# A change to a kernel

A Trainium2 kernel in raw Bass. Each change is traced through the code before it is run; then its result is given, and at the end why.

## The inputs

From the reference program:

~~~python
D_MODEL = 1024
BATCH = 1
SEQ = 256
DEPTH = 2
CHUNK = 64
N_MIXERS = 2
N_LAYERS_A = (DEPTH + 1) // 2
N_LAYERS_B = DEPTH // 2
SGU_BLOCK = 128
SGU_WIDTH = 2 * D_MODEL
SGU_GROUPS = 16
SGU_GROUP_DIM = SGU_WIDTH // SGU_GROUPS
RWKV_HEAD_DIM = 64
RWKV_HEADS = D_MODEL // RWKV_HEAD_DIM
DECAY_LORA = 64
AAA_LORA = 64
MV_LORA = 32
GATE_LORA = 128
FFN_HIDDEN = 4 * D_MODEL
RMS_EPS = 1e-6
LN_EPS = 1e-5
GN_EPS = 64e-5
DEPTH_2 = 1
ATTN_HEADS = 8
HEAD_DIM = 64
ATTN_WIDTH = ATTN_HEADS * HEAD_DIM
Q_BLOCK = 128
POOL_WINDOWS = (2, 4, 8, 16)
POOL_GROUPS = len(POOL_WINDOWS)
POOL_WIDTH = D_MODEL - ATTN_WIDTH
POOL_GROUP_DIM = POOL_WIDTH // POOL_GROUPS
IN_WIDTH = 3 * ATTN_WIDTH + ATTN_HEADS + POOL_WIDTH
N_EXPERT_GROUPS = 4
EXPERTS_PER_GROUP = 8
TOP_K_EXPERT = 2
D_EXPERT = 256
N_MOD = 6
EPS = 1e-6
NEG_INF = -1e30
FGATE_BIAS_INIT = 3.0
_drawn_inputs = setup_inputs
def setup_inputs(seed=0):
    out = dict(first_inputs(seed))
    for name, value in second_inputs(seed + 1).items():
        if name != "x":
            out[name + "_2"] = value
    return out
def setup_inputs(seed=0):
    import zlib
    import numpy as np
    out = dict(_drawn_inputs(seed))
    spreads = {}
    factors = {'sgu_b_in': 4.034,
     'sgu_ln_g': 3.485,
     'sgu_ln_b': 6.029,
     'rwkv_w_lora_a': 8.0,
     'rwkv_w_lora_b': 8.0,
     'rwkv_a0': 3.892,
     'rwkv_k_k': 4.035,
     'rwkv_k_a': 3.482,
     'rwkv_ln_g': 4.721,
     'rwkv_ln_b': 7.67,
     'norm_mix_g_2': 8.0,
     'norm_ffn_g_2': 4.723,
     'norm_final_g_2': 8.534,
     'b_fgate_2': 37.508,
     'pool_scale_2': 2.828,
     'b_router_group_2': 8.0,
     'b_router_expert_2': 8.0}
    for name, (base, spread) in spreads.items():
        noise = np.random.default_rng([zlib.crc32(name.encode()), seed]).standard_normal(out[name].shape)
        drawn = base * np.exp(spread * noise) if base else spread * noise
        out[name] = __import__('jax').numpy.asarray(drawn.astype(out[name].dtype))
    for name, factor in factors.items():
        out[name] = (out[name] * factor).astype(out[name].dtype)
    return out
~~~

## The kernel

This version passes the check below. Parts that the changes do not touch are left out, as marked.

~~~python
from contextlib import ExitStack
import numpy as np
import concourse.bass as bass
from concourse import mybir
F32 = mybir.dt.float32
F32R = mybir.dt.float32r
ALU = mybir.AluOpType
ACT = mybir.ActivationFunctionType
AX = mybir.AxisListType
P = 128
SEQ, D = 256, 1024
TT = SEQ // P
# ... lines 13 to 28 left out
EXPERTS = NG * NE
DE = 256
NMOD = 6
CAP = 32
FOUR = 4
QUAD = FOUR * CAP
EXTRA = 16
STEPS, EXTRA_STEPS = EXPERTS // FOUR, EXTRA // FOUR
# ... lines 37 to 41 left out
SLOT = 2048
# ... lines 43 to 97 left out
def attention_constants():
    t, s = np.arange(P)[:, None], np.arange(P)[None, :]
    diag = np.where(s <= t, 0.0, NEG)
# ... lines 101 to 120 left out
def build(nc, a, out):
    with ExitStack() as ctx:
        sems = {}
        def sem(name):
            if name not in sems:
                sems[name] = ctx.enter_context(nc.semaphore(name))
            return sems[name]
        where = [(nc.sbuf_base + 31) // 32 * 32]
        def sb(name, cols, dt=F32, at=None):
            offset = where[0] if at is None else at
            t = nc.alloc_sbuf_tensor_at(name, [P, cols], dt, offset=offset)
            if at is None:
                where[0] = offset + (4 * cols + 31) // 32 * 32
            return t
        raw = [sb(f"raw{i}", SLOT) for i in range(RING)]
        whi = [sb(f"whi{i}", SLOT, F32R) for i in range(RING)]
        wlo = [sb(f"wlo{i}", SLOT, F32R) for i in range(RING)]
        X = sb("X", TT * D)
        arena_at = where[0]
        arena = sb("arena", 11 * SLOT + SLOT // 2)
        cst_at = where[0]
        cst = sb("cst", NCST)
        col = sb("col", NCOL)
        small = sb("small", 640)
        diag = sb("diag", SEQ)
        zeros_bf = nc.alloc_sbuf_tensor_at("zeros_bf", [P, P], mybir.dt.bfloat16, offset=where[0])
        where[0] += 2 * P
        zeros, zero_cols = zeros_bf[:, :], zeros_bf[:, 0:1].to_broadcast([P, 512])
        assert where[0] <= nc.sbuf_usable_end, where[0]
        Xv = X[:, :].rearrange("p (t d) -> p t d", t=TT)
        def slot(i, n=1):
            return arena[:, i * SLOT:(i + n) * SLOT]
        def slot_r(name, i, cols, skip=0):
            return sb(name, cols, F32R, at=arena_at + 4 * (i * SLOT + skip))
# ... lines 155 to 176 left out
        Hh = slot_r("Hh", 2, SLOT)
        Hl = slot_r("Hl", 3, SLOT)
# ... lines 179 to 181 left out
        Ch = slot_r("Ch", 5, SLOT)
        Cl = slot_r("Cl", 6, SLOT)
        ChT, ClT = tiles(Ch[:, :]), tiles(Cl[:, :])
        Fh = slot_r("Fh", 0, 1024)
        Fl = slot_r("Fl", 0, 1024, 1024)
        r_h, r_xx, r_xs = tiles(slot(0)), tiles(slot(1)), tiles(slot(4))
        r_la = slot(8).rearrange("p (k n) -> p k n", k=KT)
        r_la_past = slot(9).rearrange("p (k n) -> p k n", k=KT)
        one_less = small[:, 64:96]
        r_lb = arena[:, 11 * SLOT:11 * SLOT + D]
        r_mid = slot(10)[:, 0:SEQ]
        r_sg, r_cum, r_a = tiles(slot(5)), tiles(slot(6)), tiles(slot(7))
        r_k, r_kk, r_r = tiles(slot(9)), tiles(slot(10)), tiles(slot(8))
        r_squares, r_prod = tiles(slot(8)), tiles(slot(8))
        r_headrows = arena[0:HEADS, 11 * SLOT:11 * SLOT + D]
        r_norm = small[0:HEADS, 128:384]
        r_v = tiles(slot(0), TT)
        r_at, r_rt, r_kt, r_bt = tiles(slot(5)), tiles(slot(7)), tiles(slot(9)), tiles(slot(10))
        def heads(i):
            return slot(i).rearrange("p (t h s) -> p t h s", t=TT, h=HEADS)
        r_M, r_Y, r_Aak, r_Ark, r_Arb = heads(1), heads(2), heads(3), heads(4), heads(6)
        r_btm, r_ktm = heads(8), heads(10)
        r_PS = arena[:, SLOT:9 * SLOT].rearrange("p (w t h s) -> p t h w s", w=2, t=4 * TT, h=HEADS)
        r_Arbb = arena[:, 6 * SLOT:10 * SLOT].rearrange("p (w t h s) -> p t h w s", w=2, t=2 * TT, h=HEADS)
        r_GT = slot(3).rearrange("p (c j s) -> p c j s", c=NCH, j=KT)
        r_yn, r_gT = tiles(slot(2), TT), tiles(slot(9))
        r_Z = arena[:, 11 * SLOT:11 * SLOT + D].rearrange("p (b j v) -> p b j v", b=2, j=KT)
        r_gb = arena[:, 11 * SLOT:11 * SLOT + D]
        MASKED = {"Arb": (r_Arb, "incl_upper", 8), "Aak": (r_Aak, "strict_upper", 16), "Ark": (r_Ark, "incl_upper", 16)}
        MATRIX_STEPS = [("M", 0, 0), ("B", 0, 2), ("M", 1, 6), ("B", 1, 0), ("K", 0, 4), ("K", 1, 0)]
        r_art = arena[:, 5 * SLOT:9 * SLOT].rearrange("p (w j n) -> p w j n", w=2, n=SEQ)[:, :, 0:KT, :]
        r_Aark = arena[:, 3 * SLOT:5 * SLOT].rearrange("p (w t h s) -> p t h w s", w=2, t=TT, h=HEADS)
        def quarter(q):
            return slice(8 * (q % 2) + q // 2, 8 * (q % 2) + 8, 2)
        NR = NG + EXPERTS
        W_SMALL = KT * AH + KT * NR + PG * P
        B_SMALL = AH + NR
        s_w = slot(1)[:, 0:W_SMALL]
        s_b = slot(1)[:, W_SMALL:W_SMALL + B_SMALL]
        s_c = slot(1)[:, W_SMALL + B_SMALL:W_SMALL + B_SMALL + ATTC]
        wf_both = sb("wf", 2 * KT * FR, F32R, at=cst_at + 4 * CST["strict_lower"])
        wf = [wf_both[:, KT * FR * n:KT * FR * (n + 1)] for n in range(2)]
        w_f = s_w[:, 0:KT * AH].rearrange("p (k n) -> p k n", k=KT).unsqueeze(2).to_broadcast([P, KT, 2, AH])
        def wf_part(n, odd):
            rows = wf[n].rearrange("p (k m) -> p k m", k=KT)[:, :, ODD * odd:ODD * odd + 2 * AH]
            return rows.rearrange("p k (two n) -> p k two n", two=2)
        w_r = s_w[:, KT * AH:KT * (AH + NR)].rearrange("p (k n) -> p k n", k=KT)
        w_pool = s_w[:, KT * (AH + NR):].rearrange("p (g n) -> p g n", g=PG)
        causal = s_c[:, 0:3 * P]
        cum = s_c[:, 3 * P:3 * P + TT * SEQ].rearrange("p (t n) -> p t n", t=TT)
        f_cols = s_c[:, 3 * P + TT * SEQ:]
        cact = scr[:, 8:16]
        modcol = scr[:, 16:64]
        gain2 = scr[:, 64:80]
        macc = slot(5, 3)
        ADA = ((0, 1), (3, 4), (2, 5))
        def modulation_rows(section):
            at = [s_ for pair in ADA for s_ in pair].index(section)
            return macc[:, D * at:D * (at + 1)]
        gates = slot(10).rearrange("p (m d) -> p m d", m=2)
        finrow_first, finrow = arena[:, 11 * SLOT:11 * SLOT + D], slot(10)[:, 0:D]
        scaled_x = tiles(slot(9), TT)
        x_normal = tiles(slot(9), TT)
        rstd_first = scr[:, 80:82]
        ss_first, std_first, eps_first = scr[:, 82:84], scr[:, 84:86], scr[:, 86:88]
        qT, kT = tiles(slot(5)[:, 0:1024], 4), tiles(slot(5)[:, 1024:2048], 4)
        vtm, utm = tiles(slot(6)[:, 0:1024], TT), tiles(slot(6)[:, 1024:2048], TT)
        poolm = slot(7).rearrange("p (t g n) -> p t g n", t=TT, g=PG)
        f_at = 11 * SLOT
        f_e = arena[0:FR, f_at:f_at + SEQ]
        f_a = arena[0:FR, f_at + 384:f_at + 640]
        f_b = arena[0:FR, f_at + 640:f_at + 896]
        f_bh = tiles(slot(4)[:, 0:4 * SEQ], 4)[0:FR]
        prob_at = CST["strict_lower"]
        def prob(h):
            if h // 2 % 2 == 0:
                return slot(8)[:, 384 * (h % 2):384 * (h % 2 + 1)]
            return cst[:, prob_at + 384 * (h % 2):prob_at + 384 * (h % 2 + 1)]
        def probT(h):
            place, n = (slot(0), h) if h < 5 else (slot(9), h - 5) if h < 7 else (slot(4)[:, 1024:SLOT], 0)
            return place[:, 384 * n:384 * (n + 1)]
        pdiff = slot(4)[:, 1408:1920].rearrange("p (b n) -> p b n", b=2)
        att_max, att_sum = gst[:, 0:2 * AH], gst[:, 2 * AH:4 * AH].rearrange("p (t h) -> p t h", t=TT)
        att_out = tiles(slot(5)[:, 0:1024], TT)
        moe_index = nc.alloc_sbuf_tensor_at("moe_index", [P, EXTRA + 1], mybir.dt.int32, offset=where[0])
        where[0] += 64
        assert where[0] <= nc.sbuf_usable_end, where[0]
        iota = small[:, 384:512]
        slots12, extra_slots = (scr[:, at:at + 4].rearrange("p (w t) -> p w t", w=2) for at in (0, 128))
        r_h5 = tiles(slot(8))
        G12 = slot(8)[:, 0:4 * QUAD].rearrange("p (w t n) -> p w t n", w=2, t=TT)
        Gw, Gr, scatter = ([slot(8)[:, (4 + 4 * n + 2 * b) * QUAD:(6 + 4 * n + 2 * b) * QUAD] for b in range(2)]
                           for n in range(3))
        token_weight = [arena[:, 11 * SLOT + 204 + 2 * w:11 * SLOT + 206 + 2 * w] for w in range(2)]
        picked = [tiles(slot(4)[:, 1024 * b:1024 * (b + 1)]) for b in range(2)]
        e_silu, e_hid = (slot(6)[:, DE * n:DE * (n + 1)].rearrange("p (k f) -> p k f", k=2) for n in range(2))
        e_hidT = slot(6)[:, 2 * DE:3 * DE].rearrange("p (k s) -> p k s", k=2)
        e_out = slot(6)[:, 1024:2048]
        shift_w = slot(6)[:, 0:KT * NR].rearrange("p (k n) -> p k n", k=KT)
        shift_sum, shift_bias = (slot(6)[:, (KT + n) * NR:(KT + n + 1) * NR] for n in range(2))
        ring_at = (nc.sbuf_base + 31) // 32 * 32
        spare = [sb(f"wkv{i}", SLOT, at=ring_at + 4 * SLOT * (RING + i)).rearrange("p (t h s) -> p t h s", t=TT, h=HEADS)
                 for i in range(6)]
        r_level, r_X = [None, *spare[:4], r_M], spare[5]
        r_Q = spare[4].rearrange("p t h s -> p (t h s)")[:, 0:1024].rearrange("p (i h s) -> p i h s", i=4, h=8)
        def ring_slot(i):
            return spare[i].rearrange("p t h s -> p (t h s)")
        r_bv, r_B, r_sq = tiles(ring_slot(0), TT), tiles(ring_slot(2)), ring_slot(3)
        r_AU = sb("wkvAU", 2 * SLOT, at=ring_at + 4 * SLOT * (RING + 6)).rearrange("p (w t h s) -> p t h w s", w=2, t=TT,
# ... lines 291 to 300 stand in the diff
        C2h, C2l = slot_r("C2h", 8, SLOT), slot_r("C2l", 9, SLOT)
        C2hT, C2lT = tiles(C2h[:, :]), tiles(C2l[:, :])
        ro = arena[:, 11 * SLOT:11 * SLOT + D]
        ps = ctx.enter_context(nc.psum_tensor("ps", [P, 8, 512], F32))
        x_part, acc_done = sem("x_part"), sem("acc_done")
        ACC_BEFORE = {"sgu_out": 0, "ffn0": 3, "rwkv_o": 27, "ffn1": 30, "out2": 54}
        def nth(m):
            return ROOTS.index(m) + 1
        FIRST_BANKS = (6, 4, 5, 7)
        def gathered(step, part):
            return part + 1 + (4 + 2 * (step - 1) if step else 0)
        def products_of(group):
            return group - 1
        def first_sum(t):
            return sums(3, TT - 1) + 2 * t + 1
        PARTED = (2, 5, "g")
        def sums(m, t):
            before = sum(2 * TT if v in PARTED else TT for v in NORMS[:NORMS.index(m)])
            return before + (2 if m in PARTED else 1) * (t + 1)
        def part(b):
            return Xv[:, b // 2, 512 * (b % 2):512 * (b % 2 + 1)]
        raw_in = [sem(f"raw_in{i}") for i in range(RING)]
        hi_done, lo_done, used = sem("hi_done"), sem("lo_done"), sem("pieces_done")
        lo_vector = sem("lo_vector")
        FFN1, IN2, ROUNDS = FIRST["ffn1"], FIRST["in2"], FFN // 512
        MIX, MIX_OUT = FIRST["rwkv_k"], FIRST["rwkv_o"]
        BY_VECTOR = sorted([*range(MIX + 1, MIX_OUT, 2), *range(MIX_OUT + 2, IN2 + 1)])
        def low_of(n):
            earlier = sum(v < n for v in BY_VECTOR)
            return (lo_vector, earlier + 1) if n in BY_VECTOR else (lo_done, n - earlier + 1)
        def low_of_round(r, j):
            return lo_vector, r * 4 + (BY_VECTOR.index(FFN1) + j + 1)
        def piece(ring, n, k):
            return ring[n % RING][:, :].rearrange("p (k n) -> p k n", k=k)
        block = ctx.enter_context(nc.Block())
        def krows(w):
            return w.rearrange("(k p) n -> p k n", p=P)
        ffn_w1 = [krows(a["ffn_w1"][i]) for i in range(2)]
        ffn_w2 = [krows(a["ffn_w2"][i]) for i in range(2)]
        w_expert = [a[f"w_expert_{name}_2"][0].rearrange("g e (p k) n -> p (g e) (k n)", p=P)
                    for name in ("gate", "up", "down")]
        @block.sync
        def _(sp):
            def load(n, src, i=None, k=KT, per=0):
                if i is not None:
                    sp.wait_ge(lo_done, i * per + (n - RING + 1))
                elif n >= RING:
                    sp.wait_ge(*low_of(n - RING))
                sp.dma_start(piece(raw, n, k), src).then_inc(raw_in[n % RING], 16)
            sp.dma_start(Xv[:, 0, :], a["x"][0][0:P, :]).then_inc(sem("x_in0"), 16)
            sp.dma_start(ident, a["consts"][:, CST["ident"]:CST["ident"] + P]).then_inc(sem("ident_in"), 16)
            sp.dma_start(Xv[:, 1, :], a["x"][0][P:SEQ, :]).then_inc(sem("x_in1"), 16)
            sp.dma_start(col[:, :], a["cols"]).then_inc(sem("col_in"), 16)
            w = krows(a["sgu_w_in"][0])
            for c in range(8):
                at = SGU + 512 * (c // 2)
                load(FIRST["sgu_v"] + c, w[:, 4 * (c % 2):4 * (c % 2) + 4, at:at + 512], k=4)
            for c in range(8):
                load(FIRST["sgu_u"] + c, w[:, :, 256 * c:256 * (c + 1)])
            w = krows(a["sgu_w_out"][0])
            for c in range(8):
                load(FIRST["sgu_out"] + c, w[:, 2 * c:2 * c + 2, :], k=2)
            n = FIRST["ffn0"]
            with sp.Fori(0, ROUNDS) as i:
                for j in range(2):
                    load(n + j, ffn_w1[0][:, :, bass.ds(i * 512 + 256 * j, 256)], i, per=4)
                for j in range(2):
                    load(n + 2 + j, ffn_w2[0][:, bass.ds(i * 4 + 2 * j, 2), :], i, k=2, per=4)
            def ffn1_load(r, j):
                sp.wait_ge(*(low_of_round(r - 1, j) if r else low_of(FFN1 + j - RING)))
                src = (ffn_w1[1][:, :, 512 * r + 256 * j:512 * r + 256 * (j + 1)] if j < 2 else
                       ffn_w2[1][:, 4 * r + 2 * (j - 2):4 * r + 2 * (j - 1), :])
                sp.dma_start(piece(raw, FFN1 + j, KT if j < 2 else 2), src).then_inc(raw_in[j], 16)
            def ada_load(r, j):
                sections, k = ADA[(3 * r + j) // KT], (3 * r + j) % KT
                src = krows(a["w_ada_2"][0])[:, k, :].rearrange("p (s d) -> p s d", s=NMOD)
                sp.wait_ge(sem("ada_used"), 3 * r + j + 1)
                sp.dma_start(tiles(slot(8 + j), 2), src[:, sections[0]:sections[1] + 1:sections[1] - sections[0], :]
                             ).then_inc(sem(f"ada_in{j}"), 16)
            for name, which in (("rwkv_k", 1), ("rwkv_r", 0), ("rwkv_v", 2)):
                w = krows(a["rwkv_w_rkv"][0, which])
                for c in range(4):
                    if name == "rwkv_v":
                        load(FIRST[name] + c, w[:, 4 * (c % 2):4 * (c % 2) + 4, 512 * (c // 2):512 * (c // 2 + 1)], k=4)
                    else:
                        load(FIRST[name] + c, w[:, :, 256 * c:256 * (c + 1)])
            w = krows(a["rwkv_w_o"][0])
            for c in range(4):
                load(FIRST["rwkv_o"] + c, w[:, 2 * c:2 * c + 2, :], k=2)
            for j in range(4):
                ffn1_load(0, j)
            for j in range(3):
                ffn1_load(1, j)
            for j in range(3):
                ada_load(0, j)
            for r in range(1, ROUNDS):
                ffn1_load(r, 3)
                ada_load(r, 0)
                for j in range(3):
                    if r + 1 < ROUNDS:
# ... lines 401 to 408 stand in the diff
                    at = 3 * 512 + AH if c < 6 else 2 * 512
                    load(FIRST["in2"] + c, w[:, 4 * (c % 2):4 * (c % 2) + 4, at:at + 512], k=4)
            w = krows(a["w_out_2"][0])
            for c in range(4):
                k = (2 * c + KT // 2) % KT
                load(FIRST["out2"] + c, w[:, k:k + 2, :], k=2)
            def out2(n):
                return PIECES - RING + n
            FREE = [low_of(out2(0)), low_of(out2(1)), (used, IN2 + 8), (used, IN2 + 8), (sem("pool_mm"), 4),
                    (used, out2(0) + 1), (used, out2(0) + 1), low_of(out2(2)), (sem("av_mm"), TT), low_of(out2(3)),
                    (sem("att_tp"), 2), (used, out2(1) + 1), (used, out2(1) + 1), (used, out2(2) + 1), (used, out2(2) + 1),
# ... lines 420 to 435 stand in the diff
                        expert_load(step, j, b, FOUR * step + b)
            for half in range(2):
                for b in range(FOUR):
                    if half == 0:
                        free(STEPS - 1, 2, b)
                    rows = w_expert[2][:, EXPERTS - FOUR + b, :].rearrange("p (k n) -> p k n", k=2)
                    at = slice(512 * half, 512 * (half + 1))
                    sp.dma_start(expert_place(STEPS - 1, 2, b).rearrange("p (k n) -> p k n", k=2)[:, :, at], rows[:, :, at]
                                 ).then_inc(sem("w_in_half" if half == 0 else "w_in21"), 16)
            sp.wait_ge(sem("moe_index"), 1)
            more = sp.value_load(moe_index[0:1, EXTRA:EXTRA + 1], min_val=0, max_val=EXTRA)
            with sp.If(more > 0):
                for step in range(STEPS, STEPS + EXTRA_STEPS):
                    v = []
                    for b in range(FOUR):
                        n = FOUR * (step - STEPS) + b
                        v.append(sp.value_load(moe_index[0:1, n:n + 1], min_val=0, max_val=EXPERTS - 1))
                    for j in range(3):
                        for b in range(FOUR):
                            expert_load(step, j, b, v[b])
            for t in range(TT):
                sp.wait_ge(sem("out_ready"), t + 1)
                sp.dma_start(out[0][P * t:P * (t + 1), :], Xv[:, t, :]).then_inc(sem("out_done"), 16)
            sp.wait_ge(sem("out_done"), 16 * TT)
        @block.gpsimd
        def _(pool):
            def lo(n, i=None):
                pool.wait_ge(hi_done, n + 1 if i is None else i * RING + (n + 1))
                pool.tensor_tensor(wlo[n % RING][:, :], raw[n % RING][:, :],
                                   whi[n % RING][:, :].bitcast(F32), ALU.subtract).then_inc(lo_done, 1)
            pool.wait_ge(lo_done, 1)
            for n in range(1, RING):
                lo(n)
            with pool.Fori(1, MIX // RING) as i:
                for n in range(RING):
                    lo(n, i)
            for n in range(MIX, MIX_OUT, 2):
                if n == MIX + 6:
                    pool.wait_ge(sem("xs_low"), 8)
                lo(n)
            pool.wait_ge(used, FIRST["rwkv_o"])
            pool.tensor_copy(r_Y.rearrange("p t h (s two) -> p (t h) s two", two=2)[:, :, :, 0],
                             cc("ident64").rearrange("p (s two) -> p s two", two=2)[:, :, 0].unsqueeze(1
                             ).to_broadcast([P, TT * HEADS, CH // 2])).then_inc(sem("level_masked"), 1)
            def of_level(lv):
                for t in range(TT):
                    if lv == 1:
                        pool.wait_ge(sem("mat_done"), 2 * t + 1)
                    pool.tensor_tensor(r_level[lv][:, t, :, :], r_M[:, t, :, :],
                                       cc("level_lower", CH * (lv - 1), CH).unsqueeze(1).to_broadcast([P, HEADS, CH]), ALU.mult
                                       ).then_inc(sem("level_masked"), 1)
            of_level(1)
            of_level(2)
            of_level(3)
            of_level(4)
            for name in ("Arb", "Aak", "Ark"):
                dst, mask, copied = MASKED[name]
                pool.wait_ge(sem("mat_copied"), copied)
                all_heads = dst.rearrange("p t h s -> p (t h) s")
                pool.tensor_tensor(all_heads, all_heads, cc(mask).unsqueeze(1).to_broadcast([P, TT * HEADS, CH]), ALU.mult
                                   ).then_inc(sem("mat_masked"), 1)
            for n in range(MIX_OUT, MIX_OUT + 2):
                lo(n)
            pool.wait_ge(sem("norm_xn"), TT * SCALED.index(5))
            for n in range(IN2 + 1, PIECES):
                lo(n)
        @block.scalar
        def _(act):
            def hi(n, i=0, per=0):
                if isinstance(i, int):
                    n += per * i
                    if n >= PIECES:
                        return
                    act.wait_ge(raw_in[n % RING], 16 * (n // RING + 1))
                    if n >= RING:
                        act.wait_ge(used, n - RING + 1)
                else:
                    act.wait_ge(raw_in[n % RING], i * (16 * per // RING) + 16 * (n // RING + 1))
                    act.wait_ge(used, i * per + (n - RING + 1))
                act.activation(whi[n % RING][:, :], raw[n % RING][:, :], ACT.Copy).then_inc(hi_done, 1)
# ... lines 516 to 873 left out
            def moe():
# ... lines 875 to 890 left out
                    ins.then_inc(sem("picked"), 1)
                for part in range(4):
                    copy_picked(0, part)
                def expert_step(step, last):
                    if step == 0:
                        act.wait_ge(sem("first_used"), FOUR)
                    else:
                        act.wait_ge(sem("expert_used"), products_of(3 * step))
                    act.activation(e_silu, ps[:, 6, 0:DE].rearrange("p (f k) -> p k f", k=2), ACT.Silu).then_inc(sem("e_silu"), 1)
# ... lines 900 to 902 left out
                for step in range(STEPS - 1):
                    expert_step(step, False)
                act.wait_ge(sem("moe_index"), 1)
                more = act.value_load(moe_index[0:1, EXTRA:EXTRA + 1], min_val=0, max_val=EXTRA)
                expert_step(STEPS - 1, True)
                with act.If(more > 0):
                    for part in range(2):
                        copy_picked(STEPS, part)
                    for step in range(STEPS, STEPS + EXTRA_STEPS):
                        expert_step(step, step == STEPS + EXTRA_STEPS - 1)
# ... lines 913 to 932 left out
        def _(dve):
# ... lines 934 to 1043 left out
            def ffn(layer):
# ... lines 1045 to 1064 left out
                def ada(r, j):
                    unit = 3 * r + j
                    at, k = unit // KT, unit % KT
                    section, buf = macc[:, SLOT * at:SLOT * (at + 1)], slot(8 + j)
# ... lines 1069 to 1458 left out
            def moe():
# ... lines 1460 to 1601 left out
                dve.tensor_copy(moe_index[:, EXTRA:EXTRA + 1], upto[:, EXPERTS - 1:EXPERTS]).then_inc(sem("moe_index"), 1)
                def expert_step(step, last):
# ... lines 1604 to 1607 left out
                    dve.tensor_copy(scatter[step % 2], ps[:, 7, DE:2 * DE]).then_inc(sem("scatter_copied"), 1)
                    dve.wait_ge(sem("e_silu"), step + 1)
                    if step == 0:
                        dve.wait_ge(sem("first_used"), 2 * FOUR)
                    else:
                        dve.wait_ge(sem("expert_used"), products_of(3 * step + 1))
                    dve.tensor_tensor(e_hid, ps[:, 7, 0:DE].rearrange("p (f k) -> p k f", k=2), e_silu, ALU.mult
                                      ).then_inc(sem("e_hid"), 1)
                    dve.wait_ge(sem("hidT_mm"), step + 1)
                    dve.tensor_copy(e_hidT, ps[:, 6, 0:DE].rearrange("p (k s) -> p k s", k=2)).then_inc(sem("e_hidT"), 1)
# ... lines 1618 to 1622 left out
                def second_half(step):
                    dve.wait_ge(sem("expert_used"), products_of(3 * step + 2))
                    output_half(1).then_inc(sem("e_out"), 1)
                settle()
                for step in range(STEPS - 1):
                    expert_step(step, False)
                    second_half(step)
                dve.wait_ge(sem("moe_index"), 1)
                more = dve.value_load(moe_index[0:1, EXTRA:EXTRA + 1], min_val=0, max_val=EXTRA)
                expert_step(STEPS - 1, True)
                of_main = chained[0]
                with dve.If(more > 0):
                    chain_now[0], chained[0] = sem("extra_chain"), 0
                    second_half(STEPS - 1)
                    do(dve.tensor_copy(slots12, extra_slots))
                    settle()
                    next_one_hot(STEPS)
                    for step in range(STEPS, STEPS + EXTRA_STEPS - 1):
                        expert_step(step, False)
                        second_half(step)
                    expert_step(STEPS + EXTRA_STEPS - 1, True)
# ... lines 1644 to 1672 left out
        def _(pe):
# ... lines 1674 to 2279 left out
            def moe():
# ... lines 2281 to 2321 left out
                def projection(step, j):
                    pe.wait_ge(sem(f"w_in{j}{step % 2}"), 64 * (step // 2 + 1))
                    for k in range(KT):
                        if j == 0 and k % 4 == 0:
                            pe.wait_ge(sem("picked"), gathered(step, k // 4))
                        for b in range(FOUR):
                            w = expert_place(step, j, b).rearrange("p (k n) -> p k n", k=KT)
                            ins = pe.matmul(ps[CAP * b:CAP * (b + 1), 6 + j, 0:DE], picked[step % 2][:, k, CAP * b:CAP * (b + 1)],
                                            w[:, k, :], start=k == 0, stop=k == KT - 1)
                    ins.then_inc(sem("expert_used"), 1)
                def first_pair(j, b):
                    if j == 0:
                        pe.wait_ge(sem("picked"), b + 1)
                    w = expert_place(0, j, b).rearrange("p (e k n) -> p e k n", e=FOUR, k=2)
                    for k in range(2):
                        for e in range(FOUR):
                            ins = pe.matmul(ps[CAP * e:CAP * (e + 1), 6 + j, 0:DE],
                                            picked[0][:, 2 * b + k, CAP * e:CAP * (e + 1)], w[:, e, k, :],
                                            start=b == 0 and k == 0, stop=b == 3 and k == 1)
                    ins.then_inc(sem("first_used"), 1)
# ... lines 2342 to 2352 left out
                def expert_step(step, last):
# ... lines 2354 to 2361 left out
                    for t in range(TT):
                        ins = pe.transpose(ps[:, 7, DE + P * t:DE + P * (t + 1)], tiles(Gw[step % 2], TT)[:, t, :], ident)
# ... lines 2364 to 2372 left out
                        projection(step, 1)
                    pe.wait_ge(sem("e_hid"), step + 1)
                    for k in range(2):
                        ins = pe.transpose(ps[:, 6, P * k:P * (k + 1)], e_hid[:, k, :], ident)
                    ins.then_inc(sem("hidT_mm"), 1)
                    pe.wait_ge(sem("e_hidT"), step + 1)
                    if not last:
                        pe.wait_ge(sem("picked"), gathered(step + 1, 1))
                    if step == STEPS - 1:
                        pe.wait_ge(sem("w_in_half"), 64)
                    else:
                        pe.wait_ge(sem(f"w_in2{step % 2}"), 64 * (step // 2 + 1))
                    down(step, 0).then_inc(sem("down_half"), 1)
                def down(step, half):
                    for k in range(2):
                        for b in range(FOUR):
                            w = expert_place(step, 2, b).rearrange("p (k n) -> p k n", k=2)
                            ins = pe.matmul(ps[CAP * b:CAP * (b + 1), 4 + half, :], e_hidT[:, k, CAP * b:CAP * (b + 1)],
                                            w[:, k, 512 * half:512 * (half + 1)], start=k == 0, stop=k == 1)
                    return ins
                def whole_step(step):
                    expert_step(step, False)
                    down(step, 1).then_inc(sem("expert_used"), 1)
                for step in range(STEPS - 1):
                    whole_step(step)
                pe.wait_ge(sem("moe_index"), 1)
                more = pe.value_load(moe_index[0:1, EXTRA:EXTRA + 1], min_val=0, max_val=EXTRA)
                expert_step(STEPS - 1, True)
                with pe.If(more > 0):
                    pe.wait_ge(sem("w_in21"), 64 * (STEPS // 2))
                    down(STEPS - 1, 1).then_inc(sem("expert_used"), 1)
                    pe.wait_ge(sem("e_out"), 2 * STEPS)
                    next_gather(STEPS)
                    for step in range(STEPS, STEPS + EXTRA_STEPS - 1):
                        whole_step(step)
                    expert_step(STEPS + EXTRA_STEPS - 1, True)
                    pe.wait_ge(sem("e_out"), 2 * (STEPS + EXTRA_STEPS) - 1)
                pe.wait_ge(sem("e_out"), 2 * STEPS - 1)
                scatter_add(STEPS - 1, 0, True)
                pe.wait_ge(sem("w_in21"), 64 * (STEPS // 2))
                down(STEPS - 1, 1).then_inc(sem("final_mm"), 1)
                pe.wait_ge(sem("last_out"), 1)
                scatter_add(STEPS - 1, 1, True)
            ffn(0, FIRST["ffn0"])
            rwkv()
            ffn(1, FIRST["ffn1"])
            mixer2()
            moe()
def kernel(**inputs):
    import concourse.bacc as bacc
    from concourse.bass_utils import run_bass_kernel_spmd
    def columns(v):
        return np.asarray(v, np.float32).reshape(-1, P).T
    def interleaved(v):
        return np.asarray(v, np.float32).reshape(-1, P, KT).transpose(1, 0, 2).reshape(P, -1)
    g = {k: np.asarray(v) for k, v in inputs.items()}
    parts = {"norm_mix0": g["norm_mix_g"][0], "norm_mix1": g["norm_mix_g"][1],
             "norm_ffn0": g["norm_ffn_g"][0], "norm_ffn1": g["norm_ffn_g"][1],
             "b_in_u": g["sgu_b_in"][0, :SGU], "sgu_ln_g": g["sgu_ln_g"], "sgu_ln_b": g["sgu_ln_b"],
             "mu": g["rwkv_mu"], "w0": g["rwkv_w0"], "a0": g["rwkv_a0"], "k_k": g["rwkv_k_k"],
             "k_a": g["rwkv_k_a"], "r_k": g["rwkv_r_k"], "ln_g": g["rwkv_ln_g"], "ln_b": g["rwkv_ln_b"], "norm_mix2": g["norm_mix_g_2"],
             "norm_ffn2": g["norm_ffn_g_2"], "pool_scale": g["pool_scale_2"],
             "b_f": np.tile(g["b_fgate_2"].reshape(-1), P // AH), "c": g["c_2"], "b_ada": g["b_ada_2"]}
    arrays = {name: np.ascontiguousarray(g[name]) for name in DIRECT}
    placed = {name: columns(v) for name, v in parts.items()}
    placed["norm_ffn2"] = interleaved(parts["norm_ffn2"])
    b_ada = parts["b_ada"].reshape(NMOD, D)
    placed["b_ada"] = np.concatenate([columns(b_ada[:3]), interleaved(b_ada[3:])], 1)
    arrays["cols"] = np.ascontiguousarray(np.concatenate([placed[name] for name, _ in COLS], 1))
    arrays["consts"] = shape_constants()
    arrays["iota"] = np.ascontiguousarray(np.broadcast_to(np.arange(1, QUAD + 1, dtype=np.float32), (P, QUAD)))
    arrays["head_rows"] = head_rows()
    arrays["attention_consts"] = attention_constants()
    arrays["pool_matrices"] = pool_matrices().reshape(P, TT * PG * SEQ)
    def rows(w):
        return w.reshape(KT, P, -1).transpose(1, 0, 2)
    router = np.concatenate([g["w_router_group_2"][0], *g["w_router_expert_2"][0]], 1)
    arrays["w_small"] = np.ascontiguousarray(np.concatenate(
        [rows(g["w_in_2"][0][:, 3 * AW:3 * AW + AH]).reshape(P, -1), router.reshape(P, -1),
         g["w_pool_2"][0].transpose(1, 0, 2).reshape(P, -1)], 1))
# ... lines 2453 to 2459 stand in the diff
    build(nc, dram, out)
    r = run_bass_kernel_spmd(nc, [{f"in_{name}": v for name, v in arrays.items()}], core_ids=[0])
    return r.results[0]["out"]
~~~

## The check

Each version is built for the chip and then run in the instruction-level simulator with its race detector on. The run must end, and the outputs must be finite and agree with the reference within bounds. A version can fail by a data race, a semaphore race, a deadlock, NaN or inf, wrong values, a read of memory that it has not written, or a refusal by the build. The simulator fills memory that was never written with NaN and refuses most reads of bytes that still belong to an earlier tile. The race detector takes semaphore waits and drains, with what follows from them, as order. Queue order serves between TensorE's matmuls and transposes, except in the row-tile case below; on another engine it does not order a compute instruction's write after an earlier compute instruction's read, whatever the distance. It also counts as data races, when nothing orders them, two engines on one PSUM bank and 32-partition quadrant, reads included; two matmuls from different row tiles of one tiling mode into one bank and quadrant; and two Pool instructions in which different Q7 cores both read or both write the same 16 partitions, the cores being counted from each operand's start partition. A wait on an engine's compute instruction covers its earlier compute instructions. Most reads of SBUF or PSUM bytes last written under another tensor's name are refused, padding included.

## Change 1, to the kernel above

~~~diff
--- before.py
+++ after.py
@@ -291,10 +291,12 @@
                                                                                    h=HEADS)
         ring = [sb(f"ring{n}", SLOT, at=ring_at + 4 * SLOT * n)[:, :] for n in range(3 * RING)]
         w_raw, w_hi, w_lo = ring[0:RING], ring[RING:2 * RING], ring[2 * RING:3 * RING]
-        PLACES = [w_raw[0], w_raw[1], slot(2), slot(3), slot(7), w_hi[0], w_lo[0], w_raw[2], slot(0), w_raw[3], slot(5),
+        own = [sb(f"expert{i}", SLOT)[:, :] for i in range(2)]
+        assert where[0] <= nc.sbuf_usable_end, where[0]
+        PLACES = [*own, w_raw[0], w_raw[1], slot(2), slot(3), slot(7), w_hi[0], w_lo[0], w_raw[2], slot(0), w_raw[3], slot(5),
                   w_hi[1], w_lo[1], w_hi[2], w_lo[2], w_hi[3], w_lo[3], slot(1)]
         def expert_place(step, j, b):
-            n = 12 * step + 4 * j + b + (6 if step >= STEPS else 0)
+            n = 12 * step + 4 * j + b + (len(PLACES) - 12 if step >= STEPS else 0)
             return PLACES[n % len(PLACES)]
         def by_rows(t):
             return Xv[:, t, :].rearrange("p (j k) -> p k j", k=KT)
@@ -401,8 +403,13 @@
                         ffn1_load(r + 1, j)
                     if j < 2:
                         ada_load(r, j + 1)
+            def first_expert_load(j, b):
+                sp.dma_start(expert_place(0, j, b).rearrange("p (e n) -> p e n", e=FOUR),
+                             w_expert[j][:, 0:FOUR, 2 * DE * b:2 * DE * (b + 1)]).then_inc(sem(f"w_in{j}0"), 16)
             w = krows(a["w_in_2"][0])
             for c in range(8):
+                if c in (5, 7):
+                    first_expert_load(0, c // 2 - 2)
                 if c < 4:
                     load(FIRST["in2"] + c, w[:, :, 256 * c:256 * (c + 1)])
                 else:
@@ -420,16 +427,17 @@
                     (used, out2(3) + 1), (used, out2(3) + 1), (sem("position_mm"), 1)]
             def free(step, j, b):
                 n = 12 * step + 4 * j + b - (len(PLACES) if step < STEPS else 12)
-                sp.wait_ge(*(FREE[n] if n < 0 else (sem("first_used"), n + 1) if n < 8 else (sem("expert_used"), products_of(n // 4))))
+                if n < -len(FREE):
+                    return
+                sp.wait_ge(*(FREE[n + len(FREE)] if n < 0 else (sem("first_used"), n + 1) if n < 8 else (sem("expert_used"), products_of(n // 4))))
             def expert_load(step, j, b, v):
                 free(step, j, b)
                 sp.dma_start(expert_place(step, j, b).rearrange("p (o n) -> p o n", o=1), w_expert[j][:, bass.ds(v, 1), :]
                              ).then_inc(sem(f"w_in{j}{step % 2}"), 16)
             for j in range(2):
-                for b in range(FOUR):
+                for b in range(2 if j == 0 else 0, FOUR):
                     free(0, j, b)
-                    sp.dma_start(expert_place(0, j, b).rearrange("p (e n) -> p e n", e=FOUR),
-                                 w_expert[j][:, 0:FOUR, 2 * DE * b:2 * DE * (b + 1)]).then_inc(sem(f"w_in{j}0"), 16)
+                    first_expert_load(j, b)
             for step in range(STEPS):
                 for j in range(2 if step == 0 else 0, 3 if step < STEPS - 1 else 2):
                     for b in range(FOUR):
@@ -2453,7 +2461,7 @@
     arrays["b_small"] = np.concatenate([g["b_fgate_2"].reshape(1, -1), g["b_router_group_2"].reshape(1, -1),
                                         g["b_router_expert_2"].reshape(1, -1)], 1)
     arrays["sgu_w_sT"] = np.ascontiguousarray(g["sgu_w_s"][0].transpose(2, 0, 1).reshape(P, SG * P))
-    nc = bacc.Bacc("TRN2", target_bir_lowering=False, num_devices=1)
+    nc = bacc.Bacc("TRN2", target_bir_lowering=False, num_devices=1, dynamic_dma_scratch_size=1024)
     dram = {name: nc.dram_tensor(f"in_{name}", v.shape, mybir.dt.from_np(v.dtype), kind="ExternalInput").ap()
             for name, v in arrays.items()}
     out = nc.dram_tensor("out", (1, SEQ, D), F32, kind="ExternalOutput").ap()
~~~

### Trace

1. Hunks.
 - a) Two new SBUF tensors, `expert0` and `expert1`, of SLOT columns each, put at the head of PLACES. The extra-step offset becomes `len(PLACES) - 12`.
 - b) `first_expert_load` is defined on the sync queue, and two calls are placed among the in2 loads at c = 5 and 7.
 - c) `free` returns early for n < -len(FREE) and otherwise indexes FREE by n + len(FREE). The first loop skips b = 0, 1 of j = 0.
 - d) `dynamic_dma_scratch_size=1024` on Bacc.

2. Hunk a, counts. Old PLACES: w_raw[0], w_raw[1], slots 2, 3, 7, w_hi[0], w_lo[0], w_raw[2], slot 0, w_raw[3], slot 5, then w_hi[1], w_lo[1], w_hi[2], w_lo[2], w_hi[3], w_lo[3], slot 1. That is 18, and the new list has 20. FREE has 5 + 5 + 5 + 3 = 18 entries. Every old place must keep its own FREE entry.

3. Hunk c, first trips. Let L = 12*step + 4*j + b.
 - L = 2: n = -18, not below -18, so FREE[0] = low_of(out2(0)) is waited, and the place is PLACES[2] = w_raw[0].
 - L = 9: FREE[7] = low_of(out2(2)), for PLACES[9] = w_raw[2].
 - L = 19: FREE[17] = position_mm, for slot(1).
 - L = 0 and 1 would return, but they are the own tensors, which have no earlier user in the printed code.
 Each old place has the same guard as before, in the same queue order.

4. Middle trips. L = 20 reuses place 0 with n = 0 and waits first_used 1, the increment of `first_pair(0, 0)`, the reader of own[0]. L = 27 has n = 7 and waits first_used 8, for w_hi[0], read by first_pair(1, 3). L = 28 has n = 8, and products_of(2) = 1 is step 0's down(step, 1). Step 0's j = 0, 1 do not count in expert_used, so count g-1 matches group g. The reader of each reused place is ordered before the DMA.

5. Could a semaphore now be raised early enough to meet an older wait? w_in{j}{parity} is shared by steps s and s+2. The load for (s+2, j) waits group (12(s+2)+4j-20)//4 = 3s+j+1, one group after (s, j). For s = 0, j = 0 the wait is first_used 5 to 8, after all j = 0 pairs, since the scalar engine's `first_used` FOUR stands for them. The waits in front of first_pair are in lines left out. For printed waits, group 3s+j has passed its own wait before the next batch is issued, so only one batch is in flight on each semaphore. That respects the DMA warning of the Trainium skill about two transfers sharing a semaphore.

6. Last main step: free(7, 2, b) has n = 92+b-20 = 72+b, group 18, wait expert_used 17. Places 12 to 15 were last read by logical 72 to 75, step 6 j = 0, group 18. The half-1 loads raise w_in21 towards 256; step 5's wait for 192 belongs to group 17, already past. 64 (step 1) + 64 + 64 + 64 = 256 agrees with `64 * (STEPS // 2)`.

7. Extra steps: place index is L + 8, modulo 20. Step 8, j = 0: 104 % 20 = 4, and step 7, j = 0: 84 % 20 = 4. free uses L - 12 = 84, group 21, which is exactly that reader. Step 9: 116 % 20 = 16, last used by logical 76; the wait is group 24, later and safe. Step 11, j = 2, b = 3: place index 151, previous user at place index 131, step 10 j = 0; the wait is group 32, again later. No cycle: each load waits only on the preceding step.

8. Is the tail after the If still right? It calls `down(STEPS - 1, 1)` for both paths, so in the extra path place(11, 2, b) has to equal place(7, 2, b). Before: 92 % 18 = 2 and (140 + 6) % 18 = 2, equal. Now: 92 % 20 = 12 but (140 + 8) % 20 = 8. They differ. With extra steps taken, the tail multiplies step 11's e_hidT by places 12 to 15. Those were last written at place index 132 to 135, step 10 j = 1: up-projection weights, already waited for by PE. No race and no NaN, but wrong weights.

9. When does that matter? Only `more > 0` enters it. Step 11 handles extra entries 12 to 15. With 1 to 12 entries, its one-hot should hold no token, so its output is likely added to no token, whatever the finite weights. The one-hot lines are left out. Assignments total 256 * 2 = 512, or 16 blocks of 32; more than 12 overflow blocks needs nearly all tokens on the same two or three experts. With 32 experts in 4 groups that is an extreme routing. The inputs scale router biases by 8, which may skew routing, but such a collapse is unlikely. The fault is real, though probably latent.

10. Hunk b: c = 5 gives 5//2-2 = 0, c = 7 gives 1. The destination is [P, 4, 512] of own[b], and the source is w_expert[0][:, 0:4, 512b:512b+512]. Shapes match. w_in00 gets 2 + 2 increments of 16 = 64, and j = 1 still issues four. `first_expert_load` is defined before use, and `w_expert` before the block. PE reads the bytes under the same names, `expert0` and `expert1`.

11. Do the new tensors overlap others? `sb` without `at` advances where[0] after moe_index's 64 bytes. The wkv tensors are at ring_at + 8192*(12..19), ending 65536 past the ring, inside X and the arena (8192 + 94208). Disjoint.

12. Space: own adds 16384 bytes, and scratch drops from 16 KiB to 1 KiB, giving 15360 back. So 1024 net bytes of earlier slack are needed. Ring 98304 + X 8192 + arena 94208 = 200704; NCST and NCOL are left out, so the total cannot be formed. The new assert would stop the build if it were short.

13. Does a small scratch harm any DMA? The Trainium skill places SWDGE rings in that carveout and says HWDGE does not use it. All printed dma_start calls are on sync; the pool block shown issues none. Scalar DMAs, if any are in omitted lines, are HWDGE too.

14. Weighing: the one definite fault is the tail's place mismatch, which would give wrong values only with more than 12 overflow blocks. Next is the unseen 1 KiB of slack. The riskiest new access otherwise is L = 20 overwriting own[0], closed by `(sem("first_used"), n + 1)`. The forecast is a pass, with wrong values as the main alternative.

Verdict before the run: it passes the check (chance of passing: 80 in 100).

### Result

The version failed with a data race.

~~~text
RaceCondition: Single-core race (core 0)
WRITE(moe_index_77) without proper synchronization with prior op READ(expert0_97) which is PE instruction #5891, but this WRITE is only synchronized with PE instructions through #5874.
Prior Instruction I-8760 :  PE Matmult wait:S[picked]>=1 out=[dt.float32@ps_set+3072:[[4096, 32], [1, 256]]] in=[dt.float32@expert0_97_set:[[2048, 128], [1, 256]], dt.float32@arena_62_set+8192:[[23552, 128], [1, 32]]] start_tensor_calc=True stop_tensor_calc=False tile_size=(128, 32) tile_position=(0, 0) 
Current Instruction I-3282 : DVE TensorCopy out=[dt.int32@moe_index_77_set+16:[[17, 128], [1, 1]]] in=[dt.float32@arena_62_set+23423:[[23552, 128], [1, 1]]]  update:S[moe_index]++1
~~~

## Trying a fix

The message says that the DVE's write of `moe_index` at `+16` is unordered against PE instruction #5891, a matmul reading `expert0`; the DVE is synchronized with PE only through #5874. `moe_index` holds EXTRA + 1 = 17 int32, 68 bytes, but `where[0] += 64` reserves 64. Nothing printed followed it before; the `own` line puts `expert0` there, so column 16 is `expert0`'s first word. `first_pair(0, 0)` reads it after picked 1, and the count written there would also spoil a weight. Step 11 trusted the 64. A repair must reserve all 68 bytes, rounded to 96; a wait would leave the weight spoiled. Step 8's separate tail fault is mended too: offset 12 makes 152 % 20 equal 92 % 20, with reuse distance 8.

~~~diff
--- before.py
+++ after.py
@@ -265,5 +265,5 @@
         att_out = tiles(slot(5)[:, 0:1024], TT)
         moe_index = nc.alloc_sbuf_tensor_at("moe_index", [P, EXTRA + 1], mybir.dt.int32, offset=where[0])
-        where[0] += 64
+        where[0] += (4 * (EXTRA + 1) + 31) // 32 * 32
         assert where[0] <= nc.sbuf_usable_end, where[0]
         iota = small[:, 384:512]
@@ -297,5 +297,5 @@
                   w_hi[1], w_lo[1], w_hi[2], w_lo[2], w_hi[3], w_lo[3], slot(1)]
         def expert_place(step, j, b):
-            n = 12 * step + 4 * j + b + (len(PLACES) - 12 if step >= STEPS else 0)
+            n = 12 * step + 4 * j + b + (len(PLACES) - 8 if step >= STEPS else 0)
             return PLACES[n % len(PLACES)]
         def by_rows(t):
@@ -427,5 +427,5 @@
                     (used, out2(3) + 1), (used, out2(3) + 1), (sem("position_mm"), 1)]
             def free(step, j, b):
-                n = 12 * step + 4 * j + b - (len(PLACES) if step < STEPS else 12)
+                n = 12 * step + 4 * j + b - (len(PLACES) if step < STEPS else 8)
                 if n < -len(FREE):
                     return
~~~

`expert0` now starts 96 bytes after `moe_index`, past its 68, so the two share no byte. The move costs 32 bytes of a slack that the printed lines do not give; the assert would stop the build. In the extra steps each load waits on the group of the place's last main reader or a later one, and on no later load, so no cycle arises. Another fault behind the first remains possible; a pass is likelier. Chance of passing: 83 in 100.

The patched version passed the check.

The pass confirms that reserving 96 bytes ends the overlap; the patched version was not run on a chip. The size hunk cures the fault. No output shows that the extra steps ran. The sentence before the run that a wait would leave the weight spoiled is too broad: the weight is spoiled only where the count is written before `first_pair(0, 0)` reads it. A wait of the DVE on that read would have kept the weight, but later loads into place 0 would still have overwritten the count. By the code the tail now finds step 11's down weights, but each extra load waits one group later.

## Why change 1 failed

`alloc_sbuf_tensor_at` puts a tensor at a given address; only the hand-written advance keeps the next one off it. Before the change nothing printed was placed there.

On a chip the values could be wrong: later loads into place 0 can overwrite the count before `value_load` reads it after `STEPS - 1` steps. The Trainium skill's architecture page calls unsynchronised access to the same memory a real hazard. The chip result is not run.

The trace in hindsight. Step 11 took the cursor's increment for the tensor's size. It compared the new tensors with the wkv buffers, but never with the neighbour just below. It also misplaced those buffers: they start at `ring_at + 4 * SLOT * (RING + i)`, so with `RING` = 4 they fill ring slots 4 to 11, inside the ring and not past it. They are still disjoint from the new tensors. Step 10's sentence on the names is true of what PE reads, but it misses that the first word of `expert0` is also written under `moe_index`. Step 14's claim that L = 20 is closed by `first_used` covers only readers of `expert0`, not `moe_index`, whose last word that load overwrites. The last sentence of step 4 has the same gap, because `value_load` reads that word of place 0 under the other name. Step 14 was also wrong to call the tail's mismatch the one definite fault, since the overlap is another.

Step 8's mismatch holds for the failing version: the tail's `down(STEPS - 1, 1)` uses places 12 to 15, while the last extra step's down weights are in 8 to 11. The patched version puts both in 12 to 15. Step 9 judged the trigger too rare: in blocks of 32, an expert overflows by one block from 33 tokens on, so 13 experts with 33 tokens each (429 of the 512 assignments) already give 13 overflow blocks, and no collapse onto two or three experts is needed. No printed run shows wrong output from this mismatch.

To carry over. When a change adds an allocation behind a hand-placed tensor, compute that tensor's bytes from shape and dtype and compare them with the hand-written cursor advance, even when that advance is old code.
